# A change to a kernel

A Trainium2 kernel in Tile. Each change is traced through the code before it is run; then its result is given, and at the end why.

## The inputs

From the reference program:

~~~python
D_MODEL = 1024
BATCH = 1
SEQ = 1024
DEPTH = 1
MEM_LEN = 256
NORM_EPS = 1e-6
HALF_STEP = 0.5
D_FF = 2816
RWKV_HEADS = 8
RWKV_HEAD_DIM = 64
RWKV_WIDTH = RWKV_HEADS * RWKV_HEAD_DIM
DECAY_LORA = 64
AAA_LORA = 64
GATE_LORA = 128
RWKV_GN_EPS = 64e-5
RWKV_SIZES = (RWKV_WIDTH, RWKV_WIDTH, RWKV_WIDTH, DECAY_LORA, AAA_LORA, GATE_LORA)
RWKV_COLS = 3 * RWKV_WIDTH + DECAY_LORA + AAA_LORA + GATE_LORA
SWA_Q_HEADS = 8
SWA_KV_HEADS = 2
SWA_GROUP = SWA_Q_HEADS // SWA_KV_HEADS
SWA_HEAD_DIM = 64
SWA_SIZES = (SWA_Q_HEADS * SWA_HEAD_DIM, SWA_KV_HEADS * SWA_HEAD_DIM, SWA_KV_HEADS * SWA_HEAD_DIM)
SWA_COLS = SWA_Q_HEADS * SWA_HEAD_DIM + 2 * SWA_KV_HEADS * SWA_HEAD_DIM
WINDOW = 128
BLOCK = 128
ROPE_THETA = 500000.0
ROPE_DIM = SWA_HEAD_DIM // 4
MEM_HEADS = 4
MEM_HEAD_DIM = 128
MEM_WIDTH = MEM_HEADS * MEM_HEAD_DIM
N_BRANCH = 3
BRANCH_WIDTH = 512
IN_SIZES = (RWKV_COLS, SWA_COLS, MEM_WIDTH, N_BRANCH * D_MODEL)
NEG_INF = -1e30
~~~

The reference program's inputs, by name, type and shape:

~~~text
x: float32 [1, 1024, 1024]
mem: float32 [1, 256, 1024]
positions: int32 [1, 1024]
ffn1_pre_g: float32 [1, 1024]
ffn1_w_in: float32 [1, 1024, 5632]
ffn1_w_out: float32 [1, 2816, 1024]
ffn1_post_g: float32 [1, 1024]
mix_pre_g: float32 [1, 1024]
w_in: float32 [1, 1024, 6144]
gate_b: float32 [1, 3072]
rwkv_mu: float32 [1, 1792]
rwkv_w0: float32 [1, 512]
rwkv_w_up: float32 [1, 64, 512]
rwkv_a0: float32 [1, 512]
rwkv_a_up: float32 [1, 64, 512]
rwkv_g_up: float32 [1, 128, 512]
rwkv_k_k: float32 [1, 512]
rwkv_k_a: float32 [1, 512]
rwkv_r_k: float32 [1, 8, 64]
rwkv_gn_g: float32 [1, 512]
rwkv_gn_b: float32 [1, 512]
swa_sinks: float32 [1, 8]
mem_norm_g: float32 [1, 1024]
mem_w_kv: float32 [1, 1024, 1024]
w_branch: float32 [1, 3, 512, 1024]
w_out: float32 [1, 1024, 1024]
mix_post_g: float32 [1, 1024]
ffn2_pre_g: float32 [1, 1024]
ffn2_w_in: float32 [1, 1024, 5632]
ffn2_w_out: float32 [1, 2816, 1024]
ffn2_post_g: float32 [1, 1024]
~~~

## The kernel

This version passes the check below. Parts that the changes do not touch are left out, as marked.

~~~python
import contextlib
import numpy as np
import concourse.bacc as bacc
import concourse.bass as bass
import concourse.tile as tile
from concourse import mybir
from concourse.bass_utils import run_bass_kernel_spmd
F32 = mybir.dt.float32
F32R = mybir.dt.float32r
I32 = mybir.dt.int32
ALU = mybir.AluOpType
ACT = mybir.ActivationFunctionType
AXX = mybir.AxisListType.X
P = 128
T = 1024
TH = 512
D = 1024
KD = D // P
DFF = 2816
KF = DFF // P
MEM = 256
EPS = 1e-6
KO = KF // 2
OUT_PHASES = ("a11", "s1", "s2", "s4", "s3", "a22", "a12")
OUT_FACTOR = {"a11": "b11", "s1": "t1", "s2": "t2", "s4": "b22", "s3": "t3", "a12": "b21", "a22": "t4"}
FACTORS = ("b11", "t1", "t2", "b22", "t3", "b21", "t4")
OUT_BLOCK = {"a11": 0, "a21": 1, "a22": 2, "a12": 3}
OUT_AHEAD = 6
FIRST = {"ffn1": 9, "ffn2": 13}
MIX_FIRST = (12, 13, 8, 4)
FILL = (18, 19, 14, 15)
HALVES = ((0, 0, TH), (1, 0, TH))
HALVES_OUT = ((1, 0, TH), (0, 0, TH))
TAIL = ((1, 0, TH), (0, 0, TH // 2), (0, TH // 2, TH))
NPAIR = 4
MAIN_PSUM = ("po", "px", "py", "pr", "pgate", "pq", "pb", "pw")
OPS = 8
KEEP = KO - OPS
RAWS = 2
KH = KD // 2
BRANCHES = (0, 2, 1)
ATT_BLOCKS = (18, 19, 14, 15, 16, 17, 20, 21, 22, 23)
GATES_EARLY = 13
GATES_FIRST = 8
ATT_ROW = {f: i for i, f in enumerate(ATT_BLOCKS)}
NEG = -1e30
C = 64
NC_ = T // C
DECAY = float(np.exp(-0.5))
GN_EPS = 64e-5
THETA = 500000.0
def _two_pi_parts():
    rest, parts = 2.0 * np.pi, []
    for _ in range(2):
        parts.append(float(np.ldexp(np.floor(np.ldexp(rest, 8 + 11 * len(parts))), -8 - 11 * len(parts))))
        rest -= parts[-1]
    return parts + [float(np.float32(rest))]
TWO_PI_PARTS = _two_pi_parts()
VECS = [
# ... lines 60 to 64 left out
VOFF = {}
# ... lines 66 to 69 left out
NVEC = _o
class Builder:
    def __init__(self, nc, tc, io):
        self.nc, self.tc, self.io = nc, tc, io
    def plan(self):
        seq = [("mkv_k", i) for i in range(4)] + [("mkv_v", i) for i in range(4)]
        for f in ("ffn1", "ffn2"):
            items = [(f + "_gate", j) for j in range(FIRST[f])] + [(f + "_rest", j) for j in range(FIRST[f])]
            items += [(f + "_pair", j) for j in range(FIRST[f], KF)]
            items += [(f + "_out", (ph, i)) for ph in OUT_PHASES for i in range(KO)]
            if f == "ffn1":
                seq += items
# ... lines 82 to 90 left out
        self.seq = seq
        self.raws = []
        for name, i in seq:
            f, _, kind = name.partition("_")
            if kind in ("gate", "rest", "pair"):
                self.raws += [(f + "_in", i)] + [(f + "_in", i + KF)] * (kind != "gate")
            elif kind == "out":
                if i[0] in ("s1", "s3") or i[1] % 2 == 0:
                    self.raws.append((name, i))
            else:
                self.raws.append((name, i))
        self.raw_pos, self.raw_ready = 0, []
        self.lead, self.urgent = 300, 1000
        self.op_base = self.op_use = self.op_pos = 0
        self.ops_ready = []
        self.gen = self.operands()
    def raw(self, ahead):
        used = self.raw_pos - len(self.raw_ready)
        while self.raw_pos < min(used + 1 + ahead, len(self.raws)):
            name, i = self.raws[self.raw_pos]
            t = self.wpool.tile([P, 8, P], F32, tag="w_raw", name="w_raw", bufs=RAWS)
            if name.endswith("_out"):
                ph, k = i
                if ph in ("s1", "s3"):
                    b = OUT_BLOCK["a21" if ph == "s1" else "a11"]
                    self.nc.sync.dma_start(t.rearrange("p (b c) m -> p b c m", b=2), self.io[name][k][:, b : b + 2])
                else:
                    n = min(2, KO - k)
                    b = OUT_BLOCK[{"s2": "a11", "s4": "a12"}.get(ph, ph)]
                    for q in range(n):
                        self.nc.sync.dma_start(t[:, q * 4 : q * 4 + 4], self.io[name][k + q][:, b])
            else:
                self.nc.sync.dma_start(t, self.io[name][i])
            self.raw_ready.append(t)
            self.raw_pos += 1
        return self.raw_ready.pop(0)
    def operand(self, x, engine=None, pool=None):
        pool = pool or self.wpool
        hi = pool.tile([P, 4, P], F32R, tag="w_hi", name="w_hi", bufs=OPS)
        self.nc.scalar.copy(hi, x)
        lo = pool.tile([P, 4, P], F32R, tag="w_lo", name="w_lo", bufs=OPS)
        (engine or self.nc.vector).tensor_tensor(lo, x, hi.bitcast(F32), ALU.subtract)
        return hi, lo
    def operands(self):
        V, G = self.nc.vector, self.nc.gpsimd
        for name, i in self.seq:
            kind = name.partition("_")[2]
            e1, e2 = V, G if name in ("mkv_k", "mkv_v") else V
            if kind == "out":
                yield (name, i), self.out_operand(name, *i)
                continue
            a = self.raw(RAWS - 1)
            a1, a2 = a[:, 0:4], a[:, 4:8]
            if kind != "rest":
                yield (name, i), self.operand(a1, e1)
                yield (name, i), self.operand(a2, e2)
            if kind in ("rest", "pair"):
                b = self.raw(0)
                b1, b2 = b[:, 0:4], b[:, 4:8]
                s = self.wpool.tile([P, 4, P], F32, tag="w_sum", name="w_sum", bufs=1)
                V.tensor_tensor(s, b1, b2, ALU.add)
                V.tensor_tensor(b1, a1, b1, ALU.subtract)
                V.tensor_tensor(a1, s, a1, ALU.subtract)
                yield (name, i), self.operand(a1)
                yield (name, i), self.operand(s)
                yield (name, i), self.operand(b1)
                V.tensor_tensor(a2, a2, a1, ALU.subtract)
                yield (name, i), self.operand(a2)
                yield (name, i), self.operand(b2)
    def out_operand(self, name, ph, i):
        V = self.nc.vector
        if ph in ("s1", "s3"):
            a = self.raw(RAWS - 1)
            a, b = a[:, 0:4], a[:, 4:8]
        else:
            if i % 2 == 0:
                self.out_raw = self.raw(RAWS - 1)
            a = self.out_raw[:, i % 2 * 4 : i % 2 * 4 + 4]
        if ph == "s1":
            if i == 0:
                self.out_sums = []
            tag, bufs = ("r2", 8) if i < 8 else ("acc", 16)
            s = self.qpool.tile([P, TH], F32, tag=tag, name="w_sum", bufs=bufs).rearrange("p (k c) -> p k c", c=P)
            self.out_sums.append(s)
            V.tensor_tensor(s, a, b, ALU.add)
            return self.operand(s)
        if ph == "s2":
            s = self.out_sums[i]
            V.tensor_tensor(s, s, a, ALU.subtract)
            return self.operand(s)
        if ph == "s4":
            V.tensor_tensor(a, a, self.out_sums[i], ALU.subtract)
        if ph == "s3":
            V.tensor_tensor(a, a, b, ALU.subtract)
        return self.operand(a, pool=self.keep if name == "ffn2_out" and ph == OUT_PHASES[-1] and i < KEEP else None)
    def prefetch(self):
        with self.tc.high_priority(offset=self.lead):
            while self.op_pos < self.op_base + OPS:
                o = next(self.gen, None)
                if o is None:
                    return
                self.ops_ready.append(o)
                self.op_pos += 1
    def take(self, name, i, hold=False):
        if not hold:
            self.op_base = self.op_use
        self.prefetch()
        key, op = self.ops_ready.pop(0)
        assert key == (name, i), (key, name, i)
        self.op_use += 1
        return op
    def strip(self, name, i, hold=False):
        a = self.take(name, i, hold)
        return a, self.take(name, i, True)
    @staticmethod
    def block(w, k):
        return tuple(t[:, k % 4] for t in w[k // 4])
    def vec(self, name, j=0):
        o, n = VOFF[name]
        return self.vecs[:, o + j : o + j + 1]
    def mm3(self, out, w, x, first, last, **kw):
        (wh, wl), (xh, xl) = w, x
        mm = self.nc.tensor.matmul
        mm(out, wh, xh, start=first, stop=False, **kw)
        mm(out, wh, xl, start=False, stop=False, **kw)
        mm(out, wl, xh, start=False, stop=last, **kw)
    def project(self, w, u, outs):
        for k in range(KD):
            for h, o in outs.items():
                self.mm3(o, self.block(w, k), u[k][h], k == 0, k == KD - 1)
    def product(self, ps, w, x, first=False, last=False):
        for k in range(KH):
            self.mm3(ps, tuple(t[:, k] for t in w), x[k], first and k == 0, last and k == KH - 1, skip_group_check=True)
    def psum(self, name="mm", tag=None):
        tag = tag or ("mm" if name in MAIN_PSUM else "bg")
        return self.pmm.tile([P, TH], F32, tag=tag, name=name, bufs=4)
    def rstd(self, sqs, width, pool, n=TH, columns=False, quick=False, between=None, tag=None):
        nc = self.nc
        V = nc.vector
# ... lines 230 to 236 left out
        m, y, hm, q = (pool.tile([P, 4], F32, tag="rs" + t, name="rs" + t, bufs=2)[:, :nb] for t in "myhq")
        with self.tc.high_priority(offset=self.lead):
# ... lines 239 to 253 left out
        with self.tc.high_priority(offset=self.lead):
# ... lines 255 to 259 left out
    def split(self, x, hi, lo):
        self.nc.scalar.copy(hi, x)
        self.nc.vector.tensor_tensor(lo, x, hi.bitcast(F32), ALU.subtract)
    def sum_squares(self, xs, pool):
        nc = self.nc
        n = xs[0].shape[1]
        acc = None
        for x in xs:
            sq = pool.tile([P, n], F32, tag=f"sq{n}", name="sq", bufs=3)
            nc.scalar.activation(sq, x, ACT.Square)
            if acc is None:
                acc = sq
            else:
                nc.vector.tensor_tensor(acc, acc, sq, ALU.add)
        return acc
    def pre_norm(self, x, part, gname, u, pool, tag=None):
        h, lo, hi = part
        xs = [t[h][:, lo:hi] for t in x]
        rs = self.rstd([self.sum_squares(xs, pool)], D, pool, hi - lo, tag=tag)[:, : hi - lo]
        for k in range(KD):
            if lo == 0:
                u[k][h] = self.u_tile(), self.u_tile()
            t = pool.tile([P, TH], F32, tag="un", name="un", bufs=2)[:, : hi - lo]
            self.nc.vector.scalar_tensor_tensor(t, xs[k], self.vec(gname, k), rs, ALU.mult, ALU.mult)
            self.split(t, *(y[:, lo:hi] for y in u[k][h]))
    def u_tile(self, dtype=F32R):
        return self.upool.tile([P, TH], dtype, tag="u", name="u")
    def acc_tiles(self):
        out = self.new_u()
        for h in (0, 1):
            for k in range(KD):
                out[k][h] = self.qpool.tile([P, TH], F32, tag="acc", name="acc", bufs=16)
        return out
    def project_first(self, u, h, raws):
        for raw, f in zip(raws, MIX_FIRST):
            w, o = self.strip("win", f), self.psum("pr")
            self.project(w, u, {h: o})
            self.nc.scalar.copy(raw[:, 8 + h * TH : 8 + (h + 1) * TH], o)
    def factors_norm(self, xs, part, gname, pool):
        h, lo, hi = part
        xs = [x[h][:, lo:hi] for x in xs]
        rs = self.rstd([self.sum_squares(xs, pool)], D, pool, hi - lo)[:, : hi - lo]
        for k in (0, 4, 1, 5, 2, 6, 3, 7):
            self.nc.vector.scalar_tensor_tensor(xs[k], xs[k], self.vec(gname, k), rs, ALU.mult, ALU.mult)
    def factors_first(self, xs):
        self.fs = {"b11": [], "b21": []}
        for k in range(KD):
            if k < KH:
                hi, lo = self.u_tile(), self.u_tile()
            else:
                hi, lo = (self.qpool.tile([P, TH], F32R, tag="r2", name="r2", bufs=8) for _ in (0, 1))
            self.split(xs[k][0], hi, lo)
            self.fs["b11" if k < KH else "b21"].append((hi, lo))
    def factors_begin(self, pool):
        fs = self.fs
        for n in ("t2", "b22", "t1"):
            fs[n] = [(self.u_tile(), self.u_tile()) for _ in range(KH)]
        self.t2, self.t3 = ([pool.tile([P, TH], F32, tag="t", name="t", bufs=8) for _ in range(KH)] for _ in (0, 1))
    def quarters(self, xs):
        return ([xs[k + a][h] for k in range(KH)] for h in (0, 1) for a in (0, KH))
    def factors_part(self, xs, part, pool):
        V = self.nc.vector
# ... lines 322 to 328 left out
        for k in range(KH):
            t1 = pool.tile([P, TH], F32, tag="up" if k < 2 else "m1", name="t1", bufs=2)
            V.tensor_tensor(*cut(t1, x12[k], x11[k]), ALU.subtract)
            self.split(*cut(t1, *fs["t1"][k]))
    def factors_end(self, xs):
        V = self.nc.vector
        fs = self.fs
        x11, x21, x12, x22 = self.quarters(xs)
        quarter = lambda: self.qpool.tile([P, TH], F32R, tag="acc", name="f", bufs=16)
        for k in range(KH):
            V.tensor_tensor(self.t2[k], x21[k], self.t2[k], ALU.subtract)
        fs["t3"] = [(quarter(), quarter()) for _ in range(KH)]
        fs["t4"] = [(quarter(), quarter()) for _ in range(KH)]
        for x, n in ((self.t3, "t3"), (x22, "b22"), (self.t2, "t4")):
            for k in range(KH):
                self.split(x[k], *fs[n][k])
    def ffn_in(self, f, x, fact_d, first_d, parts, norm):
        nc, V = self.nc, self.nc.vector
        with self.tc.tile_pool(reuse_waits="tile", name="ffn_in", bufs=2) as pool:
            self.factors_begin(pool)
            for part in parts:
                norm(part, pool)
                self.factors_part(x, part, pool)
            self.factors_end(x)
            for j in range(FIRST[f]):
                px, m1, g0 = self.ffn_in_gate(f + "_gate", j, pool)
                nc.gpsimd.dma_start(first_d[j, 0], m1)
                nc.gpsimd.dma_start(first_d[j, 1], g0)
            for j in range(KF):
                self.ffn_in_pair(f, j, pool, fact_d, first_d)
    def ffn_in_gate(self, name, j, pool):
        nc, fs = self.nc, self.fs
        px, py = self.psum("px"), self.psum("py")
        self.product(px, self.take(name, j), fs["b11"], True)
        x = pool.tile([P, TH], F32, tag="px", name="m1", bufs=3)
        with self.tc.high_priority(offset=self.urgent):
            nc.scalar.copy(x, px)
        self.product(py, self.take(name, j), fs["b21"], True, True)
        g = pool.tile([P, TH], F32, tag="gate", name="g", bufs=5)
        with self.tc.high_priority(offset=self.urgent):
# ... lines 369 to 371 left out
    def ffn_in_pair(self, f, j, pool, fact_d, first_d):
        nc, fs = self.nc, self.fs
        V = nc.vector
        ahead = j < FIRST[f]
        name = f + ("_rest" if ahead else "_pair")
        if ahead:
            px = self.psum("px")
            m1 = pool.tile([P, TH], F32, tag="m1", name="m1", bufs=2)
            g0 = pool.tile([P, TH], F32, tag="gate", name="g", bufs=5)
            nc.sync.dma_start(m1, first_d[j, 0])
            nc.sync.dma_start(g0, first_d[j, 1])
        else:
            px, _, g0 = self.ffn_in_gate(name, j, pool)
        def out(ps, what):
            t = pool.tile([P, TH], F32, tag="px", name=what, bufs=3)
            with self.tc.high_priority(offset=self.lead):
                if ahead:
                    V.tensor_tensor(t, ps, m1, ALU.add)
                else:
                    nc.scalar.copy(t, ps)
            return t
        pz = self.psum("pz")
        self.product(px, self.take(name, j), fs["t2"], ahead)
        x = out(px, "u1")
        self.product(pz, self.take(name, j), fs["t1"], True)
        z = out(pz, "m5")
        self.product(px, self.take(name, j), fs["t3"])
        up = pool.tile([P, TH], F32, tag="up", name="up", bufs=2)
        with self.tc.high_priority(offset=self.lead):
            V.tensor_tensor(up, px, z, ALU.add)
        self.product(pz, self.take(name, j), fs["b22"], last=True)
        g1 = pool.tile([P, TH], F32, tag="gate", name="g", bufs=5)
# ... lines 404 to 407 left out
        temp = lambda n: pool.tile([P, TH], F32, tag="t", name=n, bufs=8)
# ... lines 409 to 433 left out
    def out_hidden(self, fact_d):
        for ph in OUT_PHASES:
            for i in range(KO):
                x = self.qpool.tile([P, TH], F32, tag="hid", name="hid", bufs=3)
                self.nc.sync.dma_start(x, fact_d[FACTORS.index(OUT_FACTOR[ph]), i])
                hi, lo = self.u_tile(), self.u_tile()
                self.split(x, hi, lo)
                yield hi, lo
    def out_next(self):
        with self.tc.high_priority(offset=self.lead):
            while len(self.hid_ready) <= OUT_AHEAD:
                x = next(self.hid_gen, None)
                if x is None:
                    break
                self.hid_ready.append(x)
        return self.hid_ready.pop(0)
    def out_step(self, ps, w, x, first, last, cols=slice(0, TH)):
        for m in range(4):
            self.mm3(ps[m][:, cols], tuple(t[:, m] for t in w), tuple(t[:, cols] for t in x), first, last, skip_group_check=True)
    def out_evict(self, ph, ps, acc, cols=slice(0, TH)):
        o, h = {"a11": (0, 0), "a12": (0, 0), "s2": (0, 1), "s4": (0, 1), "s1": (4, 1), "s3": (4, 1), "a22": (4, 0)}[ph]
        for m in range(4):
            if h not in acc[o + m]:
                acc[o + m][h] = self.qpool.tile([P, TH], F32, tag="acc", name="acc", bufs=16)
            out, p = acc[o + m][h][:, cols], ps[m][:, cols]
            with self.tc.high_priority(offset=self.lead):
                if ph in ("a11", "s1", "s2", "a22"):
                    self.nc.scalar.copy(out, p)
                else:
                    self.nc.vector.tensor_tensor(out, p, out, ALU.add)
    def ffn_outs(self, f, fact_d, acc, parts):
        self.hid_gen, self.hid_ready = self.out_hidden(fact_d), []
        kept, self.between = [], None
        last = OUT_PHASES[-1]
        banks = {}
        def steps(ph, a, b, part=None, keep=False):
            cols = slice(*part[1:]) if part else slice(0, TH)
            for i in range(a, b):
                if keep and i < len(kept):
                    w, x = kept[i]
                else:
                    w, x = self.take(f + "_out", (ph, i)), self.out_next()
                    if keep:
                        kept.append((w, x))
                self.out_step(banks[ph], w, x, i == 0 and ph in ("a11", "s1", "a12"), i == KO - 1 and ph in ("s4", "a22", "a12"), cols)
        def begin(ph):
            if ph in ("a11", "s1", "a12"):
                banks[ph] = [self.psum("po" if ph == "a11" else "pu") for _ in range(4)]
            else:
                banks[ph] = banks["a11" if ph in ("s2", "s3", "a22") else "s1"]
        for ph in OUT_PHASES[:-1]:
            begin(ph)
            n = 0
            if ph == "a22":
                n = 3
                steps(ph, 0, n)
                if parts is TAIL:
                    n = 6
                    self.between = lambda: steps("a22", 3, 6)
                yield parts[0], "post"
                self.between = None
            steps(ph, n, KO)
            self.out_evict(ph, banks[ph], acc)
        begin(last)
        if parts is not TAIL:
            steps(last, 0, 2)
            yield parts[0], "pre"
            steps(last, 2, KO)
            self.out_evict(last, banks[last], acc)
            yield parts[1], "all"
            return
        a, b = parts[1:]
        steps(last, 0, KO, a, True)
        self.out_evict(last, banks[last], acc, slice(*a[1:]))
        steps(last, 0, 5, b, True)
        self.between = lambda: steps(last, 5, 9, b, True)
        yield a, "all"
        self.between = None
        steps(last, 9, KO, b, True)
        self.out_evict(last, banks[last], acc, slice(*b[1:]))
        yield b, "all"
    def residual(self, res, part, tile):
        h, lo, hi = part
        xr = []
        for k in range(KD):
            t = tile()[:, lo:hi]
            self.nc.sync.dma_start(t, res[:, k, h * TH + lo : h * TH + hi])
            xr.append(t)
        return xr
    def res_tile(self):
        return self.qpool.tile([P, TH], F32, tag="r2", name="x_re", bufs=8)
    def post_norm(self, acc, part, gcol, xr, pool, save=None, tag=None):
        nc = self.nc
        h, lo, hi = part
        cols = slice(h * TH + lo, h * TH + hi)
        xs = [acc[k][h][:, lo:hi] for k in range(KD)]
        end = save is self.io["out"]
        with self.tc.high_priority(offset=self.urgent if end else 0):
# ... lines 532 to 540 left out
    def new_u(self):
        return [{} for _ in range(KD)]
    def mixer_consts(self, cp):
        nc, io = self.nc, self.io
        V = nc.vector
        self.lora = cp.tile([P, 512], F32, name="lora")
        nc.scalar.dma_start(self.lora, io["lora"])
        self.g_up = cp.tile([P, 512], F32, name="g_up")
        nc.scalar.dma_start(self.g_up, io["g_up"])
        self.center = cp.tile([P, C], F32, name="center")
        for q in (0, 64):
            V.tensor_scalar(self.center[q : q + 64], self.ident[q : q + 64, q : q + 64], 1.0 / C, None, ALU.subtract)
        self.bones = cp.tile([P, P], F32, name="bones")
# ... lines 554 to 556 left out
        self.gmask = cp.tile([P, 2, C], F32, name="gmask")
# ... lines 558 to 562 left out
        self.neg_kk = cp.tile([P, NPAIR], F32, name="neg_kk")
        o = VOFF["rwkv_k_k"][0]
        V.tensor_scalar(self.neg_kk, self.vecs[:, o : o + 4], -1.0, None, ALU.mult)
        self.half_ka, self.half_w0, self.half_a0 = (cp.tile([P, NPAIR], F32, name="half_" + n) for n in ("ka", "w0", "a0"))
# ... lines 567 to 569 left out
        self.one_ka = cp.tile([P, NPAIR], F32, name="one_ka")
        V.tensor_scalar(self.one_ka, self.half_ka, -1.0, 1.0, ALU.mult, ALU.add)
        self.half_gb = cp.tile([P, 24], F32, name="half_gb")
        o = VOFF["gate_b"][0]
        V.tensor_scalar(self.half_gb, self.vecs[:, o : o + 24], 0.5, None, ALU.mult)
        self.ln_half = cp.tile([P, 1], F32, name="ln_half")
        V.memset(self.ln_half, float(np.log(0.5)))
        self.sinks = cp.tile([P, 8], F32, name="sinks")
        nc.scalar.dma_start(self.sinks, io["sinks"])
        self.rope_c = cp.tile([P, 2], F32, name="rope_c")
        nc.scalar.dma_start(self.rope_c, io["rope_c"])
        self.half_pi = cp.tile([P, 1], F32, name="half_pi")
        V.memset(self.half_pi, float(np.pi / 2))
        self.wmask = cp.tile([P, 2 * P], F32, name="wmask")
# ... lines 584 to 588 left out
        self.gn_eps = cp.tile([P, 1], F32, name="gn_eps")
# ... lines 590 to 600 left out
        cur, before = (self.chunked(raw[:, i : i + T], out) for i in (8, 7))
        nc.vector.tensor_tensor(out, before, cur, ALU.subtract)
        nc.vector.scalar_tensor_tensor(out, out, self.vec("rwkv_mu", f), cur, ALU.mult, ALU.add)
    def raw_tile(self):
        raw = self.rawpool.tile([P, T + 8], F32, tag="raw", name="raw", bufs=len(MIX_FIRST))
        self.nc.gpsimd.memset(raw[:, 0:8], 0.0)
        return raw
    @staticmethod
    def chunked(x, like):
        return x.rearrange("p (c t) -> p c t", t=C) if len(like.shape) == 3 else x
    def rwkv_prep(self, u, pool, pk_d, ab_d, bonus_d):
        nc = self.nc
        V, S = nc.vector, nc.scalar
        t4 = lambda n: pool.tile([P, T], F32, tag="t4", name=n)
        ch = lambda x: x.rearrange("p (c t) -> p c t", t=C)
        smask = pool.tile([P, T], mybir.dt.bfloat16, name="smask", bufs=1)
        nc.gpsimd.memset(smask, 1.0)
        nc.gpsimd.memset(ch(smask)[:, :, 0:1], 0.0)
        low = pool.tile([P, T], F32, name="low", bufs=1)
# ... lines 620 to 625 left out
        for p in range(NPAIR):
            pk = pool.tile([P, NC_, 5, C], F32, tag="pk", name="pk", bufs=2)
# ... lines 628 to 667 left out
            for half in (0, 1):
# ... lines 669 to 674 left out
                ab = pool.tile([P, 8, C], F32, tag="ab", name="ab", bufs=1)
# ... lines 676 to 689 left out
    def rwkv_invert(self, pool, ab_d, inv_d):
        nc = self.nc
        V = nc.vector
        x = pool.tile([P, C, C], F32, name="inv", bufs=1)
        nc.sync.dma_start(x, ab_d.rearrange("c p q s t -> (c p q) s t"))
        for j in range(1, C - 1):
            n = C - 1 - j
            tmp = pool.tile([P, C * C // 4], F32, tag="itmp", name="itmp", bufs=1)
# ... lines 698 to 702 left out
    def rwkv_chain(self, pool, pk_d, inv_d, y):
        nc = self.nc
        V, S, G = nc.vector, nc.scalar, nc.gpsimd
# ... lines 706 to 708 left out
        ROWS = (lo, hi)
        W4 = NPAIR * C
        v3 = lambda ps, a=0: ps[:, a : a + W4].rearrange("p (n t) -> p n t", t=C)
        for c in range(NC_):
            f = pool.tile([P, NPAIR, 5, C], F32, tag="f", name="f", bufs=3)
            nc.sync.dma_start(f, pk_d[c])
            d = pool.tile([P, NPAIR, C], F32, tag="dinv", name="dinv", bufs=2)
            for q in (0, 1):
                nc.sync.dma_start(d[ROWS[q]], inv_d[c, :, q].rearrange("p s t -> s p t"))
            gz = pool.tile([P, 2, NPAIR, 2, C], F32, tag="gz", name="gz", bufs=2)
            bk = pool.tile([P, 2, NPAIR, C], F32, tag="bk", name="bk", bufs=2)
            uv = pool.tile([P, 2, NPAIR, C], F32, tag="uv", name="uv", bufs=2)
            if sv is None:
                sv = pool.tile([P, 2, NPAIR, C], F32, tag="sv", name="sv", bufs=2)
# ... lines 723 to 751 left out
            z = pool.tile([P, NPAIR, C], F32, tag="z", name="z", bufs=2)
            V.tensor_copy(z, v3(pz))
            sw = pool.tile([P, NPAIR, C], F32, tag="sw", name="sw", bufs=2)
# ... lines 755 to 763 left out
            if c < NC_ - 1:
# ... lines 765 to 768 left out
                t = pool.tile([P, NPAIR, C], F32, tag="ts", name="ts", bufs=2)
                V.tensor_tensor(t, v3(pS), self.wc[:, c, :].rearrange("p n -> p n ()").broadcast_to([P, NPAIR, C]), ALU.mult)
                sv2 = pool.tile([P, 2, NPAIR, C], F32, tag="sv", name="sv", bufs=2)
# ... lines 772 to 782 left out
    def rwkv_finish(self, pool, y, bonus_d, ya_d):
        nc = self.nc
        V, S = nc.vector, nc.scalar
        rs = pool.tile([P, NPAIR, T], F32, name="yrs", bufs=1)
        halves = [(p, slice(h * TH, (h + 1) * TH)) for p in range(NPAIR) for h in (0, 1)]
        for p, cols in halves:
            sq = pool.tile([P, TH], F32, tag="fin", name="ysq", bufs=3)
# ... lines 790 to 795 left out
        for p, cols in halves:
            bo = pool.tile([P, TH], F32, tag="fin", name="bo_in", bufs=3)
# ... lines 798 to 805 left out
    def gate_block(self, g, u, pool, gate_d):
        ps = {h: self.psum("pgate") for h in (0, 1)}
        self.project(self.strip("win", 24 + g), u, ps)
        self.gate_out(g, ps, pool, gate_d)
    def gate_out(self, g, ps, pool, gate_d):
        t = pool.tile([P, T], F32, tag="gate", name="gate", bufs=2)
        for h in (0, 1):
            self.nc.scalar.activation(t[:, h * TH : (h + 1) * TH], ps[h], ACT.Tanh, scale=0.5, bias=self.half_gb[:, g : g + 1])
        self.nc.sync.dma_start(gate_d[g], t)
    def gate_blocks_by_half(self, gs, u, pool, gate_d, between):
        ws = [self.strip("win", 24 + g, n > 0) for n, g in enumerate(gs)]
        ps = [{h: self.psum("pgate") for h in (0, 1)} for _ in gs]
        for h in (0, 1):
            for w, p in zip(ws, ps):
                self.project(w, u, {h: p[h]})
            if h == 0:
                out = between()
        for g, p in zip(gs, ps):
            self.gate_out(g, p, pool, gate_d)
        return out
    def memory_load(self, pool):
        self.mem_x = pool.tile([P, KD, MEM], F32, name="mem_x", bufs=1)
        for a in (0, KH):
            self.nc.sync.dma_start(self.mem_x[:, a : a + KH], self.io["memT"][:, a : a + KH])
    def memory_kv(self, pool, km_d, vm_d):
        nc, x = self.nc, self.mem_x
        V = nc.vector
        hi = pool.tile([P, KD, MEM], F32R, name="mem_hi", bufs=1)
        lo = pool.tile([P, KD, MEM], F32R, name="mem_lo", bufs=1)
# ... lines 835 to 839 left out
        for a in (0, KH):
            sq = pool.tile([P, KH, MEM], F32, tag="mem_sq", name="mem_sq", bufs=1)
            nc.scalar.activation(sq, x[:, a : a + KH], ACT.Square)
            s = pool.tile([P, MEM], F32, tag="mem_ss", name="mem_ss", bufs=2)
# ... lines 844 to 846 left out
        rs = pool.tile([P, MEM], F32, name="mem_rs", bufs=1)
        nc.scalar.copy(rs, ps[:, :MEM])
        for h in range(4):
# ... lines 850 to 853 left out
            t = pool.tile([P, MEM], F32, tag="km", name="km", bufs=2)
# ... lines 855 to 864 left out
        for i in (0, 1):
            t = pool.tile([P, 512], F32, tag="vm", name="vm", bufs=2)
            nc.scalar.activation(t, pv[i], ACT.Copy, scale=col[:, i : i + 1])
            nc.scalar.dma_start(vm_d[:, i], t)
    def rope_tables(self, pool, cos, sin):
        nc, io = self.nc, self.io
        V = nc.vector
        n = pool.tile([P, T], F32, name="turns", bufs=1)
        nc.scalar.dma_start(n.bitcast(I32), io["pos"].broadcast_to([P, T]))
        ang = pool.tile([P, T], F32, name="ang", bufs=1)
# ... lines 875 to 886 left out
    def rotate(self, x, sw, cos, sin):
        V = self.nc.vector
        V.tensor_tensor(x, x, cos, ALU.mult)
        V.tensor_tensor(sw, sw, sin, ALU.mult)
        V.tensor_tensor(x, x, sw, ALU.add)
    def load_swapped(self, sw, src):
        for q in (0, 64):
            self.nc.sync.dma_start(sw[q : q + 8], src[q + 8 : q + 16])
            self.nc.sync.dma_start(sw[q + 8 : q + 16], src[q : q + 8])
    def att_block(self, f, u, pool, att_d, halves, width=T):
        nc = self.nc
        ps = {h: self.psum("pq") for h in halves}
        self.project(self.strip("win", f), u, ps)
        n = len(halves) * TH
        t = pool.tile([P, width], F32, tag="gate", name="att", bufs=2)[:, :n]
        for i, h in enumerate(halves):
            nc.scalar.copy(t[:, i * TH : (i + 1) * TH], ps[h])
        nc.sync.dma_start(att_d[ATT_ROW[f], :, halves[0] * TH : halves[0] * TH + n], t)
    def swa(self, pool, att_d, cos, sin, kd, vt, yb_d):
        nc = self.nc
        V, S = nc.vector, nc.scalar
        mm = nc.tensor.matmul
        sws = [pool.tile([P, 4, P], F32, name=f"qsw{i}", bufs=1) for i in (0, 1)]
        for t in sws:
            nc.gpsimd.memset(t, 0.0)
        for b in range(T // P):
# ... lines 913 to 916 left out
            qs = pool.tile([P, 4, P], F32, tag="qs", name="qs", bufs=2)
# ... lines 918 to 923 left out
            sc = pool.tile([P, 8, 2 * P], F32, tag="sc", name="sc", bufs=2)
# ... lines 925 to 933 left out
            st = pool.tile([P, 5, 8], F32, tag="st", name="st", bufs=2)
# ... lines 935 to 946 left out
            pt = pool.tile([P, 8, 2, P], F32, tag="pt", name="pt", bufs=2)
# ... lines 948 to 965 left out
    def y_out(self, ps, y_d, b, pool):
        t = pool.tile([P, 4, P], F32, tag="yo", name="yo", bufs=2)
        self.nc.scalar.copy(t, ps.rearrange("p (j c) -> p j c", c=P))
        self.nc.sync.dma_start(y_d[:, :, b * P : (b + 1) * P], t)
    def mem_attention(self, pool, att_d, km, vm, yc_d):
        nc = self.nc
        V, S = nc.vector, nc.scalar
        mm = nc.tensor.matmul
        scale = float(128 ** -0.5)
        for b in range(T // P):
            banks = []
            qm = pool.tile([P, 4, P], F32, tag="qs", name="qm", bufs=2)
            nc.sync.dma_start(qm, att_d[6:10, :, b * P : (b + 1) * P].rearrange("j p t -> p j t"))
            st = pool.tile([P, 3, 4], F32, tag="mst", name="mst", bufs=2)
# ... lines 980 to 986 left out
            pr = pool.tile([P, 4, MEM], F32, tag="sc", name="mp", bufs=2)
# ... lines 988 to 993 left out
            pt = pool.tile([P, 4, 2, P], F32, tag="pt", name="mpt", bufs=2)
# ... lines 995 to 1005 left out
    def load_y(self, y_d, tile, tile_in):
        out = [[(tile(), tile()) for _ in range(4)] for _ in (0, 1)]
        for h in (0, 1):
            for k in range(4):
                t = tile_in()
                self.nc.sync.dma_start(t, y_d[:, k, h * TH : (h + 1) * TH])
                self.split(t, *out[h][k])
        return out
    def branch(self, i, y, pool, gate_d, mg, halves=(0, 1), between=None):
        for q in range(4):
            w = self.strip("wb", 4 * i + q)
            parts = [(h,) for h in halves] if q == 3 and between else [halves]
            for n, part in enumerate(parts):
                if n:
                    out = between()
                self.branch_strip(i, q, w, y, pool, gate_d, mg, part)
        return out if between else None
    def branch_strip(self, i, q, w, y, pool, gate_d, mg, halves):
        nc = self.nc
        V = nc.vector
        n = len(halves) * TH
        cols = slice(halves[0] * TH, halves[0] * TH + n)
        for o2 in (0, 1):
            o = 2 * q + o2
            g = pool.tile([P, T], F32, tag="gate", name="gin", bufs=2)[:, :n]
# ... lines 1031 to 1042 left out
    def mixer_first(self, u, pool, att_d):
        self.first = [self.raw_tile() for _ in MIX_FIRST]
        self.project_first(u, 1, self.first)
        for f in FILL:
            self.att_block(f, u, pool, att_d, (1,), TH)
        self.project_first(u, 0, self.first)
    def mixer(self, u, cp, close_raws, att_d, gate_d, km_d, vm_d):
        nc, tc, io = self.nc, self.tc, self.io
# ... lines 1051 to 1055 left out
        self.wc = cp.tile([P, NC_, NPAIR], F32, name="wc")
        self.sg = cp.tile([P, T], F32, name="sg")
        with tc.tile_pool(reuse_waits="tile", name="prep", bufs=6) as pool:
            self.rwkv_prep(u, pool, pk_d, ab_d, bonus_d)
        close_raws()
        with tc.tile_pool(reuse_waits="tile", name="gates", bufs=2) as gp:
            with tc.tile_pool(reuse_waits="tile", name="inv", bufs=1) as pool:
# ... lines 1063 to 1067 left out
            with tc.tile_pool(reuse_waits="tile", name="chain", bufs=2) as pool:
                y = pool.tile([P, NPAIR, T], F32, name="y", bufs=1)
# ... lines 1070 to 1073 left out
            with tc.tile_pool(reuse_waits="tile", name="att", bufs=1) as ap, tc.tile_pool(name="attw", bufs=2) as pool:
                cos = ap.tile([P, T], F32, name="cos")
                sin = ap.tile([P, T], F32, name="sin")
                kd = [ap.tile([P, T], F32, name=f"kd{i}") for i in (0, 1)]
                vt = ap.tile([P, T // P, P], F32, name="vt")
                km = ap.tile([P, 4, MEM], F32, name="km_in")
                vm = ap.tile([P, 2, 512], F32, name="vm_in")
                nc.sync.dma_start(km, km_d)
                nc.sync.dma_start(vm, vm_d)
                with tc.tile_pool(reuse_waits="tile", name="tables", bufs=1) as p2:
                    self.rope_tables(p2, cos, sin)
                with tc.tile_pool(reuse_waits="tile", name="kv", bufs=1) as p2:
                    k = p2.tile([P, T], F32, name="k_in")
                    nc.sync.dma_start(k, att_d[0])
                    sw = p2.tile([P, T], F32, name="k_sw")
# ... lines 1089 to 1094 left out
                with tc.tile_pool(reuse_waits="tile", name="v", bufs=1) as p2:
                    v = p2.tile([P, T], F32, name="v_in")
# ... lines 1097 to 1106 left out
                with tc.tile_pool(reuse_waits="tile", name="yin", bufs=4) as p2:
                    i = BRANCHES[0]
                    yin = lambda: p2.tile([P, TH], F32, tag="yin", name="yin", bufs=4)
# ... lines 1110 to 1114 left out
    def last_branches(self, mg, gate_d, y_d):
        merged = self.new_u()
        with self.tc.tile_pool(reuse_waits="tile", name="branch", bufs=2) as pool:
            tile = lambda: pool.tile([P, TH], F32R, tag="y", name="y", bufs=16)
            with self.tc.high_priority(offset=self.lead):
                y = self.load_y(y_d[BRANCHES[2]], tile, self.res_tile)
            for h in (0, 1):
                self.branch(BRANCHES[2], y, pool, gate_d, mg, (h,))
                for o in range(KD):
                    last = h == 1 and o == KD - 1
                    hi = self.u_tile()
                    lo = self.qpool.tile([P, TH], F32R, tag="hid", name="hid", bufs=3) if last else self.u_tile()
# ... lines 1127 to 1129 left out
    def u_by_half(self, dtype):
        out = self.new_u()
        for h in (0, 1):
            for k in range(KD):
                out[k][h] = self.u_tile(dtype)
        return out
    def out_projection(self, merged, acc):
        for part in HALVES:
            h, lo, hi = part
            for o in range(KD):
                w = self.strip("wout", o)
                ps = self.psum("pw")
                for k in range(KD):
                    self.mm3(ps[:, : hi - lo], self.block(w, k), tuple(t[:, lo:hi] for t in merged[k][h]), k == 0, k == KD - 1)
                self.nc.scalar.copy(acc[o][h][:, lo:hi], ps[:, : hi - lo])
            yield part
    def build(self):
        nc, tc, io = self.nc, self.tc, self.io
        with contextlib.ExitStack() as outer, tc.tile_pool(reuse_waits="tile", name="consts", bufs=1) as cp, \
             tc.tile_pool(reuse_waits="tile", name="w", bufs=1) as self.wpool, \
             tc.tile_pool(reuse_waits="tile", name="pmm", bufs=8, space=bass.MemoryType.PSUM) as self.pmm:
            self.plan()
            self.vecs = cp.tile([P, NVEC], F32, name="vecs")
            nc.scalar.dma_start(self.vecs, io["vecs"])
            self.ones = cp.tile([P, 1], F32, name="ones")
            nc.vector.memset(self.ones, 1.0)
            self.ident = cp.tile([P, P], F32, name="ident")
            nc.gpsimd.memset(self.ident, 1.0)
            nc.gpsimd.affine_select(self.ident, self.ident, [[1, P]], ALU.is_equal, 0.0, base=0, channel_multiplier=-1)
            self.post1 = cp.tile([P, 8], F32, name="post1")
            nc.vector.tensor_scalar(self.post1, self.vecs[:, VOFF["ffn1_post_g"][0]:][:, :8], 0.5, None, ALU.mult)
            self.post2 = cp.tile([P, 8], F32, name="post2")
# ... lines 1162 to 1170 left out
            self.upool = outer.enter_context(tc.tile_pool(reuse_waits="tile", name="u", bufs=32, side="right"))
            quarters = lambda: tc.tile_pool(reuse_waits="tile", name="quarters", bufs=16, side="right")
            u = self.new_u()
            with quarters() as self.qpool:
                x = self.acc_tiles()
                with tc.tile_pool(reuse_waits="tile", name="start", bufs=1) as pool:
# ... lines 1177 to 1185 left out
                mixc = consts.enter_context(tc.tile_pool(reuse_waits="tile", name="mixc", bufs=1))
                self.rawpool = raws.enter_context(tc.tile_pool(reuse_waits="tile", name="raws", bufs=len(MIX_FIRST)))
                self.mixer_consts(mixc)
                with tc.tile_pool(reuse_waits="tile", name="ffn_out", bufs=2) as pool:
# ... lines 1190 to 1199 left out
            with quarters() as self.qpool:
# ... lines 1201 to 1205 left out
                with tc.tile_pool(reuse_waits="tile", name="out_proj", bufs=2) as pool:
# ... lines 1207 to 1210 left out
                def ready(part, pool):
                    post(part, [t[:, part[1] : part[2]] for t in xr], pool)
                    self.factors_norm(x, part, "ffn2_pre_g", pool)
                self.ffn_in("ffn2", x, fact_d, first_d, projection, ready)
                with tc.tile_pool(reuse_waits="tile", name="ffn_out", bufs=2) as pool, \
                     tc.tile_pool(reuse_waits="tile", name="keep", bufs=OPS) as self.keep:
# ... lines 1217 to 1220 left out
def _strips(w):
    k, n = w.shape
    return np.ascontiguousarray(w.reshape(k // P, P, n // P, P).transpose(2, 1, 0, 3))
def _out_strips(w):
    q = w.reshape(KO, 2, P, 2, 4, P).transpose(0, 2, 3, 1, 4, 5)
    return np.ascontiguousarray(np.stack([q[:, :, 0, 0], q[:, :, 1, 0], q[:, :, 1, 1], q[:, :, 0, 1]], axis=2))
def _feature_major(x):
    t, d = x.shape
    return np.ascontiguousarray(x.T.reshape(d // P, P, t).transpose(1, 0, 2))
def _rope_constants():
    f = np.float32(THETA) ** (-np.arange(0, 16, 2, dtype=np.float32) / np.float32(16))
    c = np.zeros((P, 2), np.float32)
    for q in (0, 64):
        for r in range(16):
            c[q + r] = f[r % 8], (-1.0 if r < 8 else 1.0)
    return c
# ... lines 1237 to 1258 left out
def make(arrays):
    nc = bacc.Bacc("TRN2", target_bir_lowering=False, num_devices=1)
    io = {}
    for name, a in arrays.items():
        io[name] = nc.dram_tensor(f"in_{name}", a.shape, mybir.dt.from_np(a.dtype), kind="ExternalInput").ap()
    io["out"] = nc.dram_tensor("out", [P, KD, T], F32, kind="ExternalOutput").ap()
    with tile.TileContext(nc) as tc:
        Builder(nc, tc, io).build()
    return nc
def kernel(**inputs):
    arrays = host_inputs(inputs)
    nc = make(arrays)
    r = run_bass_kernel_spmd(nc, [{f"in_{n}": a for n, a in arrays.items()}], core_ids=[0])
    out = r.results[0]["out"]
    return np.ascontiguousarray(out.transpose(1, 0, 2).reshape(D, T).T.reshape(1, T, D))
~~~

## The check

Each version is built for the chip and then run in the instruction-level simulator with its race detector on. The run must end, and the outputs must be finite and agree with the reference within bounds. A version can fail by a data race, a semaphore race, a deadlock, NaN or inf, wrong values, a read of memory that it has not written, or a refusal by the build. The simulator fills memory that was never written with NaN and refuses most reads of bytes that still belong to an earlier tile. Tile gives a tile its slot at its first write; tiles of one tag take their slots in the order in which the code first writes them, while other ready work may be reordered; a deadlock over slots is found when the kernel is built.

## Change 1, to the kernel above

~~~diff
--- before.py
+++ after.py
@@ -21,10 +21,10 @@
 MEM = 256
 EPS = 1e-6
 KO = KF // 2
-OUT_PHASES = ("a11", "s1", "s2", "s4", "s3", "a22", "a12")
+OUT_PHASES = ("a11", "s1", "s2", "s3", "s4", "a22", "a12")
 OUT_FACTOR = {"a11": "b11", "s1": "t1", "s2": "t2", "s4": "b22", "s3": "t3", "a12": "b21", "a22": "t4"}
 FACTORS = ("b11", "t1", "t2", "b22", "t3", "b21", "t4")
-OUT_BLOCK = {"a11": 0, "a21": 1, "a22": 2, "a12": 3}
+OUT_BLOCKS = {"a11": (0,), "s1": (1, 2), "s2": (0,), "s3": (0, 1), "s4": (3,), "a22": (2,), "a12": (3,)}
 OUT_AHEAD = 6
 FIRST = {"ffn1": 9, "ffn2": 13}
 MIX_FIRST = (12, 13, 8, 4)
@@ -36,7 +36,7 @@
 MAIN_PSUM = ("po", "px", "py", "pr", "pgate", "pq", "pb", "pw")
 OPS = 8
 KEEP = KO - OPS
-RAWS = 2
+RAWS = 5
 KH = KD // 2
 BRANCHES = (0, 2, 1)
 ATT_BLOCKS = (18, 19, 14, 15, 16, 17, 20, 21, 22, 23)
@@ -92,35 +92,28 @@
         self.raws = []
         for name, i in seq:
             f, _, kind = name.partition("_")
+            halves = (slice(0, 4), slice(4, 8))
             if kind in ("gate", "rest", "pair"):
-                self.raws += [(f + "_in", i)] + [(f + "_in", i + KF)] * (kind != "gate")
+                for j in (i,) if kind == "gate" else (i, i + KF):
+                    self.raws += [(self.io[f + "_in"][j][:, q], j >= KF) for q in halves]
             elif kind == "out":
-                if i[0] in ("s1", "s3") or i[1] % 2 == 0:
-                    self.raws.append((name, i))
+                self.raws += [(self.io[name][i[1]][:, b], False) for b in OUT_BLOCKS[i[0]]]
             else:
-                self.raws.append((name, i))
+                self.raws += [(self.io[name][i][:, q], False) for q in halves]
         self.raw_pos, self.raw_ready = 0, []
         self.lead, self.urgent = 300, 1000
         self.op_base = self.op_use = self.op_pos = 0
         self.ops_ready = []
         self.gen = self.operands()
-    def raw(self, ahead):
+    def raw_half(self, up=False):
+        pool, tag, bufs = (self.fpool, "t", 8) if up else (self.wpool, "w_raw", RAWS)
+        return pool.tile([P, TH], F32, tag=tag, name="w_raw", bufs=bufs).rearrange("p (k c) -> p k c", c=P)
+    def raw(self):
         used = self.raw_pos - len(self.raw_ready)
-        while self.raw_pos < min(used + 1 + ahead, len(self.raws)):
-            name, i = self.raws[self.raw_pos]
-            t = self.wpool.tile([P, 8, P], F32, tag="w_raw", name="w_raw", bufs=RAWS)
-            if name.endswith("_out"):
-                ph, k = i
-                if ph in ("s1", "s3"):
-                    b = OUT_BLOCK["a21" if ph == "s1" else "a11"]
-                    self.nc.sync.dma_start(t.rearrange("p (b c) m -> p b c m", b=2), self.io[name][k][:, b : b + 2])
-                else:
-                    n = min(2, KO - k)
-                    b = OUT_BLOCK[{"s2": "a11", "s4": "a12"}.get(ph, ph)]
-                    for q in range(n):
-                        self.nc.sync.dma_start(t[:, q * 4 : q * 4 + 4], self.io[name][k + q][:, b])
-            else:
-                self.nc.sync.dma_start(t, self.io[name][i])
+        while self.raw_pos < min(used + RAWS, len(self.raws)):
+            src, up = self.raws[self.raw_pos]
+            t = self.raw_half(up)
+            self.nc.sync.dma_start(t, src)
             self.raw_ready.append(t)
             self.raw_pos += 1
         return self.raw_ready.pop(0)
@@ -139,15 +132,14 @@
             if kind == "out":
                 yield (name, i), self.out_operand(name, *i)
                 continue
-            a = self.raw(RAWS - 1)
-            a1, a2 = a[:, 0:4], a[:, 4:8]
+            a1 = self.raw()
             if kind != "rest":
                 yield (name, i), self.operand(a1, e1)
+            a2 = self.raw()
+            if kind != "rest":
                 yield (name, i), self.operand(a2, e2)
             if kind in ("rest", "pair"):
-                b = self.raw(0)
-                b1, b2 = b[:, 0:4], b[:, 4:8]
-                s = self.wpool.tile([P, 4, P], F32, tag="w_sum", name="w_sum", bufs=1)
+                b1, b2, s = self.raw(), self.raw(), self.raw_half()
                 V.tensor_tensor(s, b1, b2, ALU.add)
                 V.tensor_tensor(b1, a1, b1, ALU.subtract)
                 V.tensor_tensor(a1, s, a1, ALU.subtract)
@@ -159,13 +151,9 @@
                 yield (name, i), self.operand(b2)
     def out_operand(self, name, ph, i):
         V = self.nc.vector
+        a = self.raw()
         if ph in ("s1", "s3"):
-            a = self.raw(RAWS - 1)
-            a, b = a[:, 0:4], a[:, 4:8]
-        else:
-            if i % 2 == 0:
-                self.out_raw = self.raw(RAWS - 1)
-            a = self.out_raw[:, i % 2 * 4 : i % 2 * 4 + 4]
+            b = self.raw()
         if ph == "s1":
             if i == 0:
                 self.out_sums = []
@@ -345,6 +333,7 @@
     def ffn_in(self, f, x, fact_d, first_d, parts, norm):
         nc, V = self.nc, self.nc.vector
         with self.tc.tile_pool(reuse_waits="tile", name="ffn_in", bufs=2) as pool:
+            self.fpool = pool
             self.factors_begin(pool)
             for part in parts:
                 norm(part, pool)
@@ -480,7 +469,7 @@
             if ph in ("a11", "s1", "a12"):
                 banks[ph] = [self.psum("po" if ph == "a11" else "pu") for _ in range(4)]
             else:
-                banks[ph] = banks["a11" if ph in ("s2", "s3", "a22") else "s1"]
+                banks[ph] = banks["s1" if ph == "s4" else "a11"]
         for ph in OUT_PHASES[:-1]:
             begin(ph)
             n = 0
~~~

### Trace

1. The diff, hunk by hunk.
 - `OUT_PHASES` swaps s4 and s3, so the order is a11, s1, s2, s3, s4, a22, a12.
 - `OUT_BLOCK` becomes `OUT_BLOCKS`, with a tuple of block indices per phase.
 - `RAWS` goes from 2 to 5.
 - `plan` builds `self.raws` from half strips [P, 4, P], each with a flag `j >= KF`.
 - `raw_half` makes a [P, TH] F32 tile, from `fpool` tag "t" (8 slots) when the flag is set, else from `wpool` tag "w_raw" (5 slots).
 - `raw()` loses its `ahead` argument and keeps `RAWS` halves requested, the current one included.
 - `operands` calls `raw()` per half; `s` now comes from `raw_half()`, so tag "w_sum" in `wpool` disappears.
 - `out_operand` calls `raw()` once, and twice for s1 and s3.
 - `ffn_in` sets `self.fpool`.
 - `begin` maps s4 to the s1 banks and s2, s3 and a22 to the a11 banks.

2. Phase order and banks. Does s3 before s4 change any sum? s3 still accumulates in the a11 banks after s2, and its evict adds to `acc[4+m][1]`, which s1 copied. s4 accumulates in the s1 banks and adds to `acc[0+m][1]`, which s2 copied. Those are two separate bank sets, so swapping the two phases leaves both sums the same. The start flags stay on a11, s1 and a12. The new "pu" banks for a12 come after s4's evict, as the s1 banks' last reader. Values hold.

3. `out_sums`. Its tiles are written at s1, changed at s2 and read at s4: `V.tensor_tensor(a, a, self.out_sums[i], ALU.subtract)`. In tag "acc" that is 3 tiles (i = 8..10), plus 4 from a11, 4 from s1 and 4 from s2, making 15 of 16. The four new tiles of a22 come after s4's last read frees those 3. At the first a22 evict the live count is 12 + 4 = 16. It fits.

4. Block indices. `_out_strips` gives [KO, P, 4, 4, P], so `[i[1]][:, b]` is [P, 4, P], which equals the tile's view. Old s1 read `b : b + 2` from 1, hence (1, 2); old s3 read from 0, hence (0, 1); s2 read 0, s4 read 3, a22 read 2, a12 read 3. All equal the new tuples. `out_hidden` and `seq` follow `OUT_PHASES`, so the assert in `take` still sees matching keys.

5. Space. Formerly `w_raw` took 2 × 4 KiB and `w_sum` 2 KiB per partition, 10 KiB in all; now it is 5 × 2 KiB = 10 KiB. No growth in `wpool`, and tag "t" keeps 8 slots of 2 KiB.

6. Is `self.fpool` set before the first flagged half? For ffn1 there are 9 gate strips, i.e. 18 gate halves. Before `ffn_in`, at most 8 operands and 5 raws are requested ahead, about 13 halves, fewer than 18. For ffn2 there are 26 gate halves. So the attribute exists, and it names the pool that is open at that time.

7. Tag "t". Flagged halves share it with `temp`, whose uses lie in left-out lines of `ffn_in_pair`. At a pause of the generator up to four flagged halves are live (b1, b2 and the next item's two). Whether the temporaries leave four slots cannot be counted from the printed lines; left open.

8. Tag "w_raw" in the middle of the rest or pair items. Number one item's halves 0..3 = a1, a2, b1, b2, the next item's 4..7.
 - `raw()` for a1: `used` = 0, requests 0..4.
 - For a2: requests 5. For b1: 6. For b2: 7.
 - Halves 2, 3, 6, 7 are flagged and go to "t". In "w_raw" the order is a1, a2, a1', a2', then `s`.
 Five tiles in five slots. At the next item a1, a2 and `s` have had all their uses written, so a1'', a2'' and s' take those slots. A middle trip fits exactly, because half of the look-ahead lands in "t".

9. The same count for mkv and gate items: each half is turned into an operand before the next `raw()`, and `s` is not made. One current plus four ahead is five. At the gate-to-rest change the look-ahead only moves some halves into "t", which lightens "w_raw".

10. The last pair, j = 21. What stands after it in `self.raws`? `items += [(f + "_out", (ph, i)) ...]` puts the a11 halves next, and those carry the flag `False`. Call them o0, o1, o2, and so on. Let the pair's halves be n..n+3.
 - `raw()` for a1: `used` = n, requests up to n+4, so o0 is included.
 - For a2: o1. For b1: o2. For b2: `used` = n+3, requests up to n+7, so o3.
 - Then `self.raw_half()` gives `s`, first written by `V.tensor_tensor(s, b1, b2, ALU.add)`.
 The "w_raw" order of first writes is a1, a2, o0, o1, o2, o3, s: seven tiles for five slots.

11. Can a slot come free for o3 and `s`? Earlier items' tiles can be all released; they leave only the five slots. a1, a2, o0, o1 and o2 fill them.
 - a1 is still needed by `V.tensor_tensor(a1, s, a1, ALU.subtract)`, which reads `s`.
 - a2 is still needed by `V.tensor_tensor(a2, a2, a1, ALU.subtract)`, which needs that a1.
 - o0 to o2 are released only by their own `operand` copies. These write "w_hi" tiles that the code writes after those of this pair's a1, s, b1, a2 and b2, and these depend on `s`. Tiles of one tag are first written in code order, so o0's copy cannot go ahead.
 So o3 waits for one of the five, `s` stands behind o3 in its tag, and all five wait for `s`. The cycle closes.

12. Could priority or scheduling break the cycle? `prefetch` gives all of these the same high-priority context, and the order of first writes in a tag is fixed by the code. Even were o3 let by, `s` would be the seventh tile with none of the six before it releasable. The previous code gave `s` its own "w_sum" slot and used `raw(0)` for b, which requested nothing further ahead.

13. Ranking. The phase swap, block indices, bank mapping, space and `fpool` timing all close. The shortage in step 10 is met on every schedule, at ffn1's last pair. Tag "t" in step 7 could at most produce the same kind of stop earlier. Since slot allocation is settled when the kernel is built, the forecast is that the build finds a deadlock over "w_raw" slots, before any value is computed.

Verdict before the run: it deadlocks (chance of passing: 4 in 100).

### Result

The version deadlocked.

~~~text
DeadlockException: Deadlock detected!
Tile w_raw_3929 (needed by I-3930, InstDMACopy from kernel.py::116) is waiting for a slot of tag 'w_raw' (without tag= or offset=, a tile's tag is its name) of pool 'w' (bufs=5); all of that tag's slots are held by w_raw_3731, w_raw_3751, w_raw_3885, w_raw_3905, w_raw_3927.
Tile u_4279 (needed by I-4281, InstTensorCopy from kernel.py::249) is waiting for a slot of tag 'u' (without tag= or offset=, a tile's tag is its name) of pool 'u' (bufs=32); all of that tag's slots are held by u_4255, u_4256, u_4261, u_4262, u_4267, u_4268, u_4273, u_4274, u_584, u_585, u_586, u_587, u_588, u_589, u_590, u_591, u_592, u_593, u_594, u_595, u_596, u_597, u_598, u_599, u_600, u_601, u_602, u_603, u_604, u_605, u_606, u_607.
Tile hid_4313 (needed by I-4314, InstDMACopy from kernel.py::427) is waiting for a slot of tag 'hid' (without tag= or offset=, a tile's tag is its name) of pool 'quarters' (bufs=3); all of that tag's slots are held by hid_4277, hid_4283, hid_4289.
If the tiles on a line above must be live at the same time, raise bufs= for their tag or give some of them another tag.
  line 1259, in kernel: nc = make(arrays)
  line 1254, in make: with tile.TileContext(nc) as tc:
~~~

## Trying a fix

Steps 10 and 11 found this fault: w_raw_3929 is o3, and the holders w_raw_3731, w_raw_3751, w_raw_3885, w_raw_3905 and w_raw_3927 are a1, a2, o0, o1 and o2. The repair must stop the look-ahead at o1, which leaves the fifth slot for `s`.

~~~diff
--- before.py
+++ after.py
@@ -109,7 +109,7 @@
         pool, tag, bufs = (self.fpool, "t", 8) if up else (self.wpool, "w_raw", RAWS)
         return pool.tile([P, TH], F32, tag=tag, name="w_raw", bufs=bufs).rearrange("p (k c) -> p k c", c=P)
-    def raw(self):
+    def raw(self, ahead=RAWS):
         used = self.raw_pos - len(self.raw_ready)
-        while self.raw_pos < min(used + RAWS, len(self.raws)):
+        while self.raw_pos < min(used + ahead, len(self.raws)):
             src, up = self.raws[self.raw_pos]
             t = self.raw_half(up)
@@ -140,5 +140,5 @@
                 yield (name, i), self.operand(a2, e2)
             if kind in ("rest", "pair"):
-                b1, b2, s = self.raw(), self.raw(), self.raw_half()
+                b1, b2, s = self.raw(RAWS - 1), self.raw(RAWS - 2), self.raw_half()
                 V.tensor_tensor(s, b1, b2, ALU.add)
                 V.tensor_tensor(b1, a1, b1, ALU.subtract)
~~~

With the pair at n..n+3, the calls for b1 and b2 both stop before n+6, so a1, a2, o0, o1 and `s` fill exactly five slots. Middle items also count five, and fewer halves wait in tag "t". In s1 and s3 a sixth tile waits only for `a` or `b`, whose uses need no further raw tile. No space is added. The remaining risk is a hidden fault in the reordered out phases or left-out lines. Chance of passing: 87 in 100.

The patched version passed the check.

The pass confirms that the `w_raw` cycle is gone and that the check finds no other fault in the patched version; the patched version was not run on a chip. It cures the fault and keeps the change, but gives up look-ahead: after b2, two halves are requested ahead, not four. "The repair must stop the look-ahead at o1" is too strong: by count, a separate slot for `s` would also free a1.

## Why change 1 failed

The deciding rule comes from the check's own description: tiles of one tag are first written in code order, so a temporary placed behind look-ahead tiles waits for all of them to get a slot. Before the change, the separate tag "w_sum" kept `s` out of that line, and `raw(0)` added no request between a1 and `s`.

On a chip. The build stops while the instructions are being ordered, so no program exists and nothing reaches a chip.

The trace in hindsight. Steps 10 and 11 decided it, and their count holds.

Step 7 stayed open on the left-out lines of `ffn_in_pair`, and step 13's "could at most produce the same kind of stop earlier" leaned on it. The message names no wait on "t". The patched version still shares that tag, with up to two flagged halves live at a pause instead of four, and it builds. So the pass does not show whether four would have fitted everywhere.

The phase order, block indices, bank map and `fpool` also stand in the patched version, so steps 2, 3, 4 and 6 are borne out.

To carry over. When a temporary is moved into the tag of a look-ahead buffer, count that tag's first writes in code order within each kind of item and at the change from one kind to the next, where look-ahead tiles may stop going to another tag, and ask whether any holder can be released before the temporary is written.
